# Final-norm gain broadcast moved into the shared SwiGLU helper, earlier opening of the last expert's final accumulators, row-split weight fetches and output stores

A Trainium2 kernel in Tile, reviewed for correctness before it was run.

## The reference

~~~python
import math
import jax, jax.numpy as jnp
from jax import lax
import numpy as np
D_MODEL = 1024
BATCH = 1
SEQ = 512
DEPTH = 1
N_HEADS = 8
HEAD_DIM = D_MODEL // (2 * N_HEADS)
ATTN_WIDTH = N_HEADS * 2 * HEAD_DIM
ROT_DIM = HEAD_DIM // 4
ROPE_THETA = 500000.0
Q_BLOCK = 128
POOL_WINDOWS = (2, 4, 8, 16)
N_POOL_GROUPS = len(POOL_WINDOWS)
POOL_WIDTH = D_MODEL
POOL_GROUP_DIM = POOL_WIDTH // N_POOL_GROUPS
IN_COLS = POOL_WIDTH + 3 * ATTN_WIDTH + 2 * D_MODEL
N_EXPERTS = 16
EC_CAPACITY_FACTOR = 2
D_FF = ((8 * D_MODEL // 3 + 255) // 256) * 256
RMS_EPS = 1e-6
POS_OFFSET_MAX = 1024
kernel_name = "hybrid_pool_diffattn_ec_moe_encoder"
def rms_norm(x, g):
    xf = x.astype(jnp.float32)
    y = xf * lax.rsqrt(jnp.mean(xf * xf, axis=-1, keepdims=True) + RMS_EPS)
    return y.astype(x.dtype) * g
def pool_mixer(u, w_mix, scale):
    B, S, _ = u.shape
    ug = u.reshape(B, S, N_POOL_GROUPS, POOL_GROUP_DIM)
    cs = jnp.cumsum(ug.astype(jnp.float32), axis=1)
    cs = jnp.pad(cs, ((0, 0), (1, 0), (0, 0), (0, 0)))
    t = jnp.arange(S)
    outs = []
    for g, w in enumerate(POOL_WINDOWS):
        lo = jnp.clip(t - w // 2, 0, S)
        hi = jnp.clip(t + w // 2, 0, S)
        csg = cs[:, :, g]
        win = jnp.take(csg, hi, axis=1) - jnp.take(csg, lo, axis=1)
        cnt = (hi - lo).astype(jnp.float32)[None, :, None]
        pooled = (win / cnt).astype(u.dtype) - ug[:, :, g]
        outs.append(jnp.einsum('bsc,cd->bsd', pooled, w_mix[g]))
    return jnp.concatenate(outs, axis=-1) * scale
def rotary(x, pos):
    half = ROT_DIM // 2
    inv = ROPE_THETA ** (-jnp.arange(half, dtype=jnp.float32) * 2.0 / ROT_DIM)
    ang = pos.astype(jnp.float32)[..., None] * inv
    cos = jnp.cos(ang)[:, :, None, None, :]
    sin = jnp.sin(ang)[:, :, None, None, :]
    x1 = x[..., :half].astype(jnp.float32)
    x2 = x[..., half:ROT_DIM].astype(jnp.float32)
    r = jnp.concatenate([x1 * cos - x2 * sin, x2 * cos + x1 * sin], axis=-1).astype(x.dtype)
    return jnp.concatenate([r, x[..., ROT_DIM:]], axis=-1)
def diff_attention(q, k, v, lam):
    B, S = q.shape[:2]
    nb = S // Q_BLOCK
    qb = q.reshape(B, nb, Q_BLOCK, N_HEADS, 2, HEAD_DIM).transpose(1, 0, 2, 3, 4, 5)
    scale = HEAD_DIM ** -0.5
    def one_block(qblk):
        s = jnp.einsum('bqhmd,bkhmd->bhmqk', qblk, k, preferred_element_type=jnp.float32) * scale
        p = jax.nn.softmax(s, axis=-1)
        a = p[:, :, 0] - lam * p[:, :, 1]
        return jnp.einsum('bhqk,bkhe->bqhe', a.astype(v.dtype), v)
    o = lax.map(one_block, qb)
    return o.transpose(1, 0, 2, 3, 4).reshape(B, S, N_HEADS, 2 * HEAD_DIM)
def expert_choice_ffn(h, w_router, w_gate, w_up, w_down):
    B, S, D = h.shape
    cap = EC_CAPACITY_FACTOR * S // N_EXPERTS
    logits = jnp.einsum('bsd,de->bse', h, w_router, preferred_element_type=jnp.float32)
    aff = jax.nn.softmax(logits, axis=-1)
    vals, idx = lax.top_k(aff.transpose(0, 2, 1), cap)
    xs = jax.vmap(lambda hb, ib: hb[ib])(h, idx.reshape(B, -1)).reshape(B, N_EXPERTS, cap, D)
    g = jnp.einsum('becd,edf->becf', xs, w_gate)
    u = jnp.einsum('becd,edf->becf', xs, w_up)
    y = jnp.einsum('becf,efd->becd', jax.nn.silu(g) * u, w_down) * vals[..., None].astype(h.dtype)
    flat = (jnp.arange(B)[:, None, None] * S + idx).reshape(-1)
    out = jax.ops.segment_sum(y.reshape(-1, D), flat, num_segments=B * S)
    return out.reshape(B, S, D)
def setup_inputs(seed: int = 0) -> dict:
    key = jax.random.key(seed)
    ks = jax.random.split(key, 24)
    f32 = jnp.float32
    nrm = lambda k, shape, fan_in: jax.random.normal(k, shape, f32) * (fan_in ** -0.5)
    x = jax.random.normal(ks[0], (BATCH, SEQ, D_MODEL), f32)
    offsets = jax.random.randint(ks[1], (BATCH, 1), 0, POS_OFFSET_MAX, dtype=jnp.int32)
    positions = offsets + jnp.arange(SEQ, dtype=jnp.int32)[None, :]
    return {
        "x": x,
        "positions": positions,
        "g_mix": 1.0 + 0.02 * jax.random.normal(ks[2], (DEPTH, D_MODEL), f32),
        "w_in": nrm(ks[3], (DEPTH, D_MODEL, IN_COLS), D_MODEL),
        "w_pool_mix": nrm(ks[4], (DEPTH, N_POOL_GROUPS, POOL_GROUP_DIM, POOL_GROUP_DIM), POOL_GROUP_DIM),
        "pool_scale": 1.0 + 0.02 * jax.random.normal(ks[5], (DEPTH, POOL_WIDTH), f32),
        "w_pool_out": nrm(ks[6], (DEPTH, POOL_WIDTH, D_MODEL), POOL_WIDTH),
        "lam_q1": 0.1 * jax.random.normal(ks[7], (DEPTH, HEAD_DIM), f32),
        "lam_k1": 0.1 * jax.random.normal(ks[8], (DEPTH, HEAD_DIM), f32),
        "lam_q2": 0.1 * jax.random.normal(ks[9], (DEPTH, HEAD_DIM), f32),
        "lam_k2": 0.1 * jax.random.normal(ks[10], (DEPTH, HEAD_DIM), f32),
        "g_subln": 1.0 + 0.02 * jax.random.normal(ks[11], (DEPTH, 2 * HEAD_DIM), f32),
        "w_attn_out": nrm(ks[12], (DEPTH, ATTN_WIDTH, D_MODEL), ATTN_WIDTH),
        "w_out": nrm(ks[13], (DEPTH, D_MODEL, D_MODEL), D_MODEL),
        "g_ffn": 1.0 + 0.02 * jax.random.normal(ks[14], (DEPTH, D_MODEL), f32),
        "w_router": nrm(ks[15], (DEPTH, D_MODEL, N_EXPERTS), D_MODEL),
        "w_gate": nrm(ks[16], (DEPTH, N_EXPERTS, D_MODEL, D_FF), D_MODEL),
        "w_up": nrm(ks[17], (DEPTH, N_EXPERTS, D_MODEL, D_FF), D_MODEL),
        "w_down": nrm(ks[18], (DEPTH, N_EXPERTS, D_FF, D_MODEL), D_FF),
        "g_final": 1.0 + 0.02 * jax.random.normal(ks[19], (D_MODEL,), f32),
    }
def reference(x, positions, g_mix, w_in, w_pool_mix, pool_scale, w_pool_out, lam_q1, lam_k1,
              lam_q2, lam_k2, g_subln, w_attn_out, w_out, g_ffn, w_router, w_gate, w_up, w_down,
              g_final):
    B, S, _ = x.shape
    c_q = POOL_WIDTH
    c_k = c_q + ATTN_WIDTH
    c_v = c_k + ATTN_WIDTH
    c_gp = c_v + ATTN_WIDTH
    c_ga = c_gp + D_MODEL
    for l in range(DEPTH):
        lam_init = 0.8 - 0.6 * math.exp(-0.3 * l)
        h = rms_norm(x, g_mix[l])
        z = jnp.einsum('bsd,dc->bsc', h, w_in[l])
        u_pool = z[..., :c_q]
        q = z[..., c_q:c_k].reshape(B, S, N_HEADS, 2, HEAD_DIM)
        k = z[..., c_k:c_v].reshape(B, S, N_HEADS, 2, HEAD_DIM)
        v = z[..., c_v:c_gp].reshape(B, S, N_HEADS, 2 * HEAD_DIM)
        gate_pool = jax.nn.sigmoid(z[..., c_gp:c_ga])
        gate_attn = jax.nn.sigmoid(z[..., c_ga:])
        y_pool = jnp.einsum('bsc,cd->bsd', pool_mixer(u_pool, w_pool_mix[l], pool_scale[l]), w_pool_out[l])
        q = rotary(q, positions)
        k = rotary(k, positions)
        lam = (jnp.exp(jnp.sum(lam_q1[l].astype(jnp.float32) * lam_k1[l].astype(jnp.float32)))
               - jnp.exp(jnp.sum(lam_q2[l].astype(jnp.float32) * lam_k2[l].astype(jnp.float32)))
               + lam_init)
        o = diff_attention(q, k, v, lam)
        o = rms_norm(o, g_subln[l]) * (1.0 - lam_init)
        y_attn = jnp.einsum('bsc,cd->bsd', o.reshape(B, S, ATTN_WIDTH), w_attn_out[l])
        merged = gate_pool * y_pool + gate_attn * y_attn
        x = x + jnp.einsum('bsd,de->bse', merged, w_out[l])
        x = x + expert_choice_ffn(rms_norm(x, g_ffn[l]), w_router[l], w_gate[l], w_up[l], w_down[l])
    return rms_norm(x, g_final)
_drawn_inputs = setup_inputs
def setup_inputs(seed=0):
    import zlib
    import numpy as np
    out = dict(_drawn_inputs(seed))
    spreads = {}
    factors = {'g_mix': 2.764,
     'pool_scale': 4.224,
     'lam_k1': 3.179,
     'lam_q2': 6.756,
     'lam_k2': 8.0,
     'g_subln': 4.671,
     'g_ffn': 4.361,
     'g_final': 2.831}
    for name, (base, spread) in spreads.items():
        noise = np.random.default_rng([zlib.crc32(name.encode()), seed]).standard_normal(out[name].shape)
        drawn = base * np.exp(spread * noise) if base else spread * noise
        out[name] = __import__('jax').numpy.asarray(drawn.astype(out[name].dtype))
    for name, factor in factors.items():
        out[name] = (out[name] * factor).astype(out[name].dtype)
    return out
~~~

## The kernel before

This version passed the check below.

Parts that the change does not touch are left out, as marked.

~~~python
import math
from contextlib import ExitStack
import numpy as np
import concourse.bass as bass
import concourse.tile as tile
from concourse import mybir
from concourse.masks import make_identity
F32 = mybir.dt.float32
F32R = mybir.dt.float32r
I32 = mybir.dt.int32
AF = mybir.ActivationFunctionType
ALU = mybir.AluOpType
AX = mybir.AxisListType
PSUM = bass.MemoryType.PSUM
P = 128
S = 512
D = 1024
KT = D // P
NTT = S // P
NH = 8
HD = 64
F = 2816
FH = F // 2
NF = F // P
NFH = NF // 2
NE = 16
CAP = 64
EPS = 1e-6
ROT = 16
LAM_INIT = 0.8 - 0.6 * math.exp(-0.3 * 0)
WINDOWS = (2, 4, 8, 16)
CHUNKS = ((0, 512), (512, 512), (1024, 384))
TWO_PI = 2.0 * math.pi
C1 = 6.28125
C2 = TWO_PI - C1
MAGIC = 1.5 * 2.0 ** 23
PAD = 8
NRAW = 4
CFG = {'wu': 'GVGG',
# ... lines 40 to 47 left out
 'wo': 'G',
 'wq0': 'V',
 'wk0': 'G',
 'wv0': 'G',
 'qL': 'G',
 'ropeS': 'V',
 'radd': 'V',
 'e1': 'A',
 'mixL': 'V',
 'order': 1,
 'ga': ((), (), (), (), (), (), (0, 1), (2, 3, 4)),
 'pool': (2, 2, 2, 1, 1, 0, 0, 0),
 'fills': (1, 0.3, 2, 0.5, 2.5, 1.5, 2, 1, 0.5),
 'tabs': 1}
NS1, NS2 = 4, 3
F2 = 2 * F
EDGE = 8
LOW = 2048
DOWN = 4
Q = 256
NQ = D // Q
PARTS = (((0, 512), (512, 256)), ((768, 512), (1280, 128)))
KS = ([[(0, 3)], [(3, 3)], [(6, 2)]], [[(0, 4)], [(4, 2), (6, 2)]])
JS = ([(0, 3), (3, 4), (7, 4)], [(0, 6), (6, 5)], [(0, 6), (6, 5)], [(0, 4), (4, 4), (8, 2), (10, 1)])
def down_rows(b):
    lo, hi = 11 * b, 11 * (b + 1)
    out = []
    while lo < hi:
        if lo % 2 or hi - lo == 1:
            out.append((lo // 2, lo % 2))
            lo += 1
        else:
            out.append((lo // 2, None))
            lo += 2
    return out
def block_kernel(tc, a, out):
    nc = tc.nc
    V, A, G, T, SP = nc.vector, nc.scalar, nc.gpsimd, nc.tensor, nc.sync
    ctx = ExitStack()
    def pool(name, bufs=1, **kw):
        return tc.tile_pool(name=name, bufs=bufs, reuse_waits="tile", **kw)
    def cols(i, n=P):
        return slice(i * n, (i + 1) * n)
    cst = ctx.enter_context(pool("cst"))
    ident = cst.tile([P, P], F32, name="ident")
    cv = cst.tile([P, 16], F32, name="cv")
    gv = cst.tile([P, 2, KT], F32, name="gv")
    invf, sgn2, ones1 = cv[:, 0:1], cv[:, 1:2], cv[:, 2:3]
    neghalf, halfpi = cv[:, 3:7], cv[:, 7:8]
    def rsqrt(dst, src, tmp, n):
        V.tensor_scalar(tmp, src, 1.0 / n, EPS, op0=ALU.mult, op1=ALU.add)
        G.tensor_tensor(dst, tmp, neghalf[:, 0:dst.shape[-1]], op=ALU.pow)
    def split(dst_h, dst_l, src, eng=None, scale=1.0):
        A.activation(dst_h, src, AF.Copy, scale=scale)
        if isinstance(scale, float):
            (eng or V).tensor_tensor(dst_l, src, dst_h.bitcast(F32), op=ALU.subtract)
        else:
            V.scalar_tensor_tensor(dst_l, src, scale, dst_h.bitcast(F32), op0=ALU.mult, op1=ALU.subtract)
    def mm3(ps, lh, ll, rh, rl, first, last):
        T.matmul(ps, lh, rh, start=first, stop=False)
        T.matmul(ps, lh, rl, start=False, stop=False)
        T.matmul(ps, ll, rh, start=False, stop=last)
    edge_r = ctx.enter_context(pool("edge_r", side="right"))
    edge_r.tile([P, EDGE], F32, name="edge")
# ... lines 112 to 115 left out
    psA_cm = tc.tile_pool(name="psA", bufs=2, space=PSUM, reuse_waits="tile")
    psA = psA_cm.__enter__()
    hT = p1.tile([P, 2, KT, S], F32R, name="hT")
    Ct = p1.tile([P, S], F32, name="Ct")
    St = p1.tile([P, S], F32, name="St")
    rbc = p1.tile([P, S], F32, name="rbc")
    rn = p1.tile([P, NTT], F32, name="rn")
    nlam = p1.tile([P, 1], F32, name="nlam")
    psc = p1.tile([P, KT], F32, name="psc")
    gs = p1.tile([P, 1], F32, name="gs")
    msum = p1.tile([P, KT, S], F32, name="msum")
    def bank(tag):
        return psA.tile([P, S], F32, name=tag, tag=tag)
# ... lines 129 to 135 left out
    def load_next():
        src, n, eng = queue[len(loaded)]
        hl = pair_tile()
        for c0 in range(0, n, S):
            c = slice(c0, c0 + S)
            raw = wraw[nraw[0] % NRAW]
            nraw[0] += 1
            SP.dma_start(raw, src[:, c])
            split(hl[:, 0, c], hl[:, 1, c], raw, eng=eng)
        loaded.append(hl)
    taken = [0]
    def weights(ahead=2):
# ... lines 148 to 151 left out
        return loaded[i]
    def add_w(src, n=D, eng=None):
        queue.append((src, n, eng))
    def acc_k(ps, w, xh, xl):
        for k in range(KT):
# ... lines 157 to 161 left out
    ENG = {"V": V, "G": G}
# ... lines 163 to 167 left out
    GROUPS = (3, 2, 1, 0)
# ... lines 169 to 178 left out
    def plan(h):
        qk_ = [("q", h + 1), ("k", h + 1)] if h + 1 < NH else []
        v_ = [("v", (h + 1) // 2)] if h % 2 == 1 and h + 1 < NH else []
        n0 = sum(CFG["pool"][:h])
        p_ = [("pool", n0 + i) for i in range(CFG["pool"][h])]
# ... lines 184 to 187 left out
    for h in range(NH):
        for kind, i in plan(h):
# ... lines 190 to 196 left out
            elif kind == "pool":
                add_w(a["w_c"][24 + i], eng=cfg("wg"))
                add_w(a["w_pool_out"][i], eng=cfg("wp"))
            else:
                add_w(a["w_c"][32 + i], eng=cfg("wga"))
    for d in range(KT):
# ... lines 203 to 208 left out
    def mo_tile(key):
        mo[key] = p1.tile([P, 2, S], F32R, name="mo", bufs=10)
        return mo[key]
    with pool("st", side="right") as st:
        first = []
        wraw += [wp.tile([P, S], F32, name=f"wraw{i}") for i in range(NRAW)]
        whl += [wp.tile([P, 2, D], F32R, name=f"whl{i}") for i in range(3)]
# ... lines 216 to 221 left out
        def part_w(i, c0, c1):
            raw, hl = first[i]
            c = slice(c0, c1)
            r = raw[c0 // S][:, c0 % S:c0 % S + c1 - c0]
            SP.dma_start(r, queue[i][0][:, c])
            split(hl[:, 0, c], hl[:, 1, c], r)
        def load_x(k):
            xk = st.tile([P, S], F32, name="xk", bufs=5)
            SP.dma_start(xk, a["xT"][k])
            split(hT[:, 0, k], hT[:, 1, k], xk, scale=gv[:, 0, k:k + 1])
        SP.dma_start(gv[:, 0], a["g_mix"])
        part_w(0, 0, P)
        load_x(0)
# ... lines 235 to 241 left out
        for k in range(4, KT):
            load_x(k)
        SP.dma_start(cv, a["consts"])
        load_next()
        sc0 = psA.tile([P, 2, S], F32, name="sc")
# ... lines 247 to 250 left out
        ss = st.tile([P, NTT], F32, name="ss")
        sst = st.tile([P, NTT], F32, name="sst")
        xns = []
        for t in range(NTT):
            xn = st.tile([P, D], F32, name="xn", bufs=4)
            SP.dma_start(xn, a["x"][t])
            xns.append(xn)
        make_identity(nc, ident)
        for t in range(NTT):
            junk = st.tile([P, D], F32, name="junk", bufs=1)
# ... lines 261 to 263 left out
        for t in range(NTT):
            T.transpose(pr[:, cols(t)], rn[:, t:t + 1].to_broadcast([P, P]), ident)
        A.copy(rbc, pr)
        pl_cm = pool("pl", side="right")
        pl = pl_cm.__enter__()
        bd = pl.tile([P, 4, 2, PAD], F32, name="bd")
        SP.dma_start(bd, a["border"])
        SP.dma_start(psc, a["pool_scale"])
        V.tensor_scalar(psc, psc, 0.5, None, op0=ALU.mult)
        pooled = {}
        def windows(g, sc):
            w = WINDOWS[g]
            pooled[g] = pl.tile([P, 2, 2, S], F32R, name="pooled", bufs=2)
            n = S + 2 * PAD
            for j in range(2):
                u = pl.tile([P, n], F32, name="u", bufs=2)
                V.memset(u[:, 0:PAD], 0.0)
                V.memset(u[:, S + PAD:], 0.0)
                V.tensor_tensor(u[:, PAD:S + PAD], sc[:, j], rbc, op=ALU.mult)
                cur, lo, hi, d = u, 0, n, 0
                while (1 << d) < w:
                    nx = pl.tile([P, n], F32, name="sw", bufs=2)
                    if d == 0:
                        V.tensor_tensor(nx[:, 1:n], cur[:, 0:n - 1], cur[:, 1:n], op=ALU.add)
                        lo = 1
                    else:
                        q = 1 << (d - 1)
                        V.tensor_tensor(nx[:, lo + q:hi - q], cur[:, lo:hi - 2 * q], cur[:, lo + 2 * q:hi],
                                        op=ALU.add)
                        lo, hi = lo + q, hi - q
                    cur = nx
                    d += 1
                for b, o in ((0, PAD), (1, S)):
                    V.tensor_tensor(cur[:, o:o + PAD], cur[:, o:o + PAD], bd[:, g, b], op=ALU.mult)
                pq = pl.tile([P, S], F32, name="pq", bufs=2)
# ... lines 299 to 301 left out
        def mix(g):
            wm = weights()
            for c in range(2):
# ... lines 305 to 308 left out
                mt = mo_tile(("mix", 2 * g + c))
                split(mt[:, 0], mt[:, 1], ps, scale=psc[:, 2 * g + c:2 * g + c + 1])
        def tables():
            SP.dma_start(gs, a["g_subln"])
            V.tensor_scalar(gs, gs, (1.0 - LAM_INIT) * 0.5, None, op0=ALU.mult)
            lv = st.tile([P, 4, HD], F32, name="lv")
            for i, n in enumerate(("lam_q1", "lam_k1", "lam_q2", "lam_k2")):
                SP.dma_start(lv[:, i], a[n].to_broadcast([P, HD]))
            lj = st.tile([P, 2, HD], F32, name="lj")
            ls = st.tile([P, 2], F32, name="ls")
# ... lines 319 to 321 left out
            le = st.tile([P, 2], F32, name="le")
            pi, ang, nt, sh, ch = (st.tile([P, S], F32, name="xk", bufs=5) for _ in range(5))
            pi = pi.bitcast(I32)
            SP.dma_start(pi, a["positions"].to_broadcast([P, S]))
            V.tensor_copy(ang, pi)
            V.tensor_scalar(ang, ang, invf, None, op0=ALU.mult)
            V.tensor_scalar(nt, ang, 1.0 / TWO_PI, MAGIC, op0=ALU.mult, op1=ALU.add)
            V.tensor_scalar(nt, nt, -MAGIC, None, op0=ALU.add)
            V.scalar_tensor_tensor(ang, nt, -C1, ang, op0=ALU.mult, op1=ALU.add)
            V.scalar_tensor_tensor(ang, nt, -C2, ang, op0=ALU.mult, op1=ALU.add)
            A.activation(sh, ang, AF.Sin, scale=0.5)
            V.scalar_tensor_tensor(ang, ang, -1.0, ang, op0=ALU.mult, op1=ALU.max)
            A.activation(ch, ang, AF.Sin, scale=-0.5, bias=halfpi)
            A.activation(le, ls, AF.Exp)
            V.scalar_tensor_tensor(nlam, le[:, 1:2], -LAM_INIT, le[:, 0:1], op0=ALU.add, op1=ALU.subtract)
# ... lines 337 to 342 left out
        for g in GROUPS[1:]:
            sc = psA.tile([P, 2, S], F32, name="sc")
# ... lines 345 to 350 left out
        MASK = list(range(8, 16)) + list(range(8)) + list(range(16, 32))
        at_cm = pool("at", side="right")
        scq = psA.tile([P, 2, S], F32, name="sc")
# ... lines 354 to 358 left out
    def rope(ps, kind):
        shf = at.tile([P, S], F32, name="tmp", bufs=2)
        V.stream_shuffle(shf, ps, MASK)
        t1 = at.tile([P, S], F32, name="tmp", bufs=2)
# ... lines 363 to 366 left out
        if kind == "q":
            qx = at.tile([P, 2, S], F32R, name="qx", bufs=2)
            lt = at.tile([P, S], F32R, name="lt", bufs=1)
# ... lines 370 to 374 left out
        hk = at.tile([P, S], F32R, name="hk", bufs=2)
        ky = at.tile([P, 2, S], F32R, name="ky", bufs=2)
# ... lines 377 to 382 left out
    def task(kind, i):
# ... lines 384 to 388 left out
        elif kind == "v":
            ws = (weights(1), weights(1))
            vt = vts[i] = at.tile([P, 2, NTT, 256], F32R, name="vt", bufs=2)
# ... lines 392 to 400 left out
        elif kind in ("pool", "ga"):
# ... lines 402 to 404 left out
            z = p1.tile([P, S], F32, name="gz", bufs=5)
# ... lines 406 to 414 left out
    UNITS = {"q": 4, "k": 4, "v": 8, "pool": 8, "ga": 4}
# ... lines 416 to 421 left out
    def scores(h, qt):
        qx, (hk, ky) = qk["q", h], qk["k", h]
        sc = psA.tile([P, 2, S], F32, name="sc")
# ... lines 425 to 429 left out
        sm = at.tile([P, 8], F32, name="sm", bufs=4)
        V.tensor_reduce(sm[:, 0:2], sc, axis=AX.X, op=ALU.max)
        V.tensor_scalar(sm[:, 2:4], sm[:, 0:2], -0.125, None, op0=ALU.mult)
        e = at.tile([P, 2, S], F32, name="e", bufs=2)
# ... lines 434 to 436 left out
        V.reciprocal(sm[:, 6:8], sm[:, 4:6])
        V.tensor_scalar(sm[:, 7:8], sm[:, 7:8], nlam, None, op0=ALU.mult)
        if CFG["e1"] == "A":
            A.activation(e[:, 1], e[:, 1], AF.Copy, scale=sm[:, 7:8])
        else:
            V.tensor_scalar(e[:, 1], e[:, 1], sm[:, 7:8], None, op0=ALU.mult)
        V.scalar_tensor_tensor(e[:, 0], e[:, 0], sm[:, 6:7], e[:, 1], op0=ALU.mult, op1=ALU.add)
        return e
    def transposes(e, aT, qq):
        tp = bank("at")
        for c in range(NTT):
            T.transpose(tp[:, cols(c)], e[:, 0, cols(c)], ident)
        split(aT[:, 0, :, cols(qq)], aT[:, 1, :, cols(qq)], tp.rearrange("p (c q) -> p c q", c=NTT))
    def values(h, aT, o, hf):
        vt = vts[h // 2]
        po = bank("at")
        for c in range(NTT):
            vs = cols(h % 2)
            mm3(po[:, :256], vt[:, 0, c, vs], vt[:, 1, c, vs], aT[:, 0, c], aT[:, 1, c], c == 0, c == NTT - 1)
        A.copy(o[:, cols(hf, 256)], po[:, :256])
    def subln_stats(o):
        o2 = at.tile([P, S], F32, name="tmp", bufs=2)
        A.activation(o2, o, AF.Square)
        pst = bank("at")
        for t in range(NTT):
            T.matmul(pst[:, t:t + 1], o2[:, cols(t)], ones1, start=True, stop=True)
        rs = at.tile([P, 2, NTT], F32, name="rs", bufs=2)
        rsqrt(rs[:, 0], pst[:, 0:NTT], rs[:, 1], P)
        return rs
    def subln(h, o, rs):
        pr = bank("at")
        for t in range(NTT):
            T.transpose(pr[:, cols(t)], rs[:, 0, t:t + 1].to_broadcast([P, P]), ident)
        V.scalar_tensor_tensor(o, o, gs, pr, op0=ALU.mult, op1=ALU.mult)
        ot = mo_tile(("o", h))
        split(ot[:, 0], ot[:, 1], o)
    prev = None
    for h in range(NH):
        tasks = plan(h)
# ... lines 476 to 485 left out
        o = at.tile([P, S], F32, name="o", bufs=2)
        aTs = [at.tile([P, 2, NTT, 256], F32R, name="aT", bufs=2) for _ in range(2)]
# ... lines 488 to 513 left out
    subln(*prev, rs)
    at_cm.__exit__(None, None, None)
    mg_cm = pool("mg", side="right")
    mgp = mg_cm.__enter__()
    mlow_cm = pool("mlow", side="right")
    mlow = mlow_cm.__enter__()
    late = [mlow.tile([P, 2, S], F32R, name=f"m{d}") for d in (KT - 2, KT - 1)]
    mlow.tile([P, LOW], F32, name="below")
    mg = []
    for d in range(KT):
# ... lines 524 to 526 left out
        t1 = mgp.tile([P, S], F32, name="mt", bufs=2)
        V.scalar_tensor_tensor(t1, gz[d], 1.0, ps, op0=ALU.add, op1=ALU.mult)
        V.tensor_tensor(t1, t1, msum[:, d], op=ALU.add)
        m = late[d - KT + 2] if d >= KT - 2 else mgp.tile([P, 2, S], F32R, name=f"m{d}")
        split(m[:, 0], m[:, 1], t1)
        mg.append(m)
        if d < 3:
            run(task("ga", 5 + d))
    psA_cm.__exit__(None, None, None)
    p1_cm.__exit__(None, None, None)
    po_ = ctx.enter_context(pool("post"))
    x1 = po_.tile([P, NTT, D], F32, name="x1")
    ax = po_.tile([P, F2], F32, name="ax")
    acc = ax[:, :NTT * D].rearrange("p (t d) -> p t d", t=NTT)
    hT2 = ax[:, NTT * D:NTT * D + NFH * P].rearrange("p (j q) -> p j q", j=NFH)
    tie = po_.tile([P, P], F32, name="tie")
    slots = po_.tile([P, 2 * CAP], F32, name="slots")
    wr = po_.tile([P, KT, NE], F32, name="wr")
    aff = po_.tile([P, NTT, NE], F32, name="aff")
    rf = po_.tile([P, NTT], F32, name="rf")
    for t in range(NTT):
        SP.dma_start(acc[:, t], a["x"][t])
    SP.dma_start(tie, a["tie"])
    SP.dma_start(slots, a["slots"])
    SP.dma_start(wr, a["w_router"])
    SP.dma_start(gv[:, 1], a["g_ffn"])
    V.tensor_tensor(wr, wr, gv[:, 1].unsqueeze(2).to_broadcast([P, KT, NE]), op=ALU.mult)
    po_.tile([P, EDGE], F32, name="edge")
    gfr = po_.tile([P, P], F32, name="gfr")
    SP.dma_start(gfr[0:KT], a["g_final"])
    s1 = ctx.enter_context(pool("s1"))
    psM = ctx.enter_context(tc.tile_pool(name="psM", bufs=1, space=PSUM, reuse_waits="tile"))
    def gu():
        return psM.tile([P, S], F32, name="gu", bufs=6)
    def mx():
        return psM.tile([P, S], F32, name="mx", bufs=2)
    rw = ctx.enter_context(pool("rw"))
    def act_tile():
        return rw.tile([P, FH], F32, name="act")
    rk0 = rw.tile([P, NTT, 5], F32, name="rk0")
    pb0 = rw.tile([P, S], F32, name="pb0")
    cmp_ = rw.tile([P, S], F32, name="cmp")
    turn = [0]
    def scratch(n):
        turn[0] = (turn[0] + 1) % 4 if n <= P else 0
        return cmp_[:, turn[0] * P:turn[0] * P + n]
    def count(dst, src, thr, op):
        V.tensor_scalar(scratch(src.shape[-1]), src, thr, None, op0=op, op1=ALU.add, accum_out=dst)
    def ties(dst, src, thr):
        V.scalar_tensor_tensor(scratch(P), src, thr, tie, op0=ALU.is_equal, op1=ALU.mult, accum_out=dst)
    def col(e, t):
        return aff[:, t, e:e + 1]
    def warm(*widths):
        for n in widths:
            tc.keep_in_program_order(T.matmul(gu()[:, :n], ident, x1[:, 0, :n], start=True, stop=True))
    def router(t):
        sm = rw.tile([P, 8], F32, name="smr", bufs=2)
        A.activation(acc[:, t], x1[:, t], AF.Square, accum_out=sm[:, 0:1])
        rsqrt(rf[:, t:t + 1], sm[:, 0:1], sm[:, 1:2], D)
        xt = (act_tile()[:, :D].rearrange("p (k t) -> p k t", k=KT) if t % 2 else hT2)
        for hf in range(2):
            pt = gu()
            for j in range(4):
                T.transpose(pt[:, cols(j)], x1[:, t, cols(4 * hf + j)], ident)
            if t == NTT - 1 and hf == 0:
                warm(256)
            (A.copy if hf == 0 else V.tensor_copy)(xt[:, 4 * hf:4 * hf + 4], pt.rearrange("p (k t) -> p k t", k=4))
        if t == NTT - 1:
            spread0(t - 1)
        pl_ = gu()
        for k in range(KT):
            T.matmul(pl_[:, :NE], xt[:, k], wr[:, k], start=(k == 0), stop=(k == KT - 1))
        if t == NTT - 1:
            warm(384, 384)
        V.tensor_reduce(sm[:, 2:3], pl_[:, :NE], axis=AX.X, op=ALU.max)
        V.scalar_tensor_tensor(sm[:, 3:4], sm[:, 2:3], -1.0, rf[:, t:t + 1], op0=ALU.mult, op1=ALU.mult)
        ex = rw.tile([P, NE], F32, name="ex", bufs=2)
        A.activation(ex, pl_[:, :NE], AF.Exp, bias=sm[:, 3:4], scale=rf[:, t:t + 1], accum_out=sm[:, 4:5])
        V.reciprocal(sm[:, 5:6], sm[:, 4:5])
        V.tensor_scalar(aff[:, t], ex, sm[:, 5:6], None, op0=ALU.mult)
    def spread0(t):
        pb = gu()
        T.transpose(pb[:, :P], col(0, t).to_broadcast([P, P]), ident)
        A.copy(pb0[:, cols(t)], pb[:, :P])
    def rank0(t):
        for i in range(t):
            count(rk0[:, i, t:t + 1], pb0[:, cols(t)], col(0, i), ALU.is_gt)
            count(rk0[:, t, i:i + 1], pb0[:, cols(i)], col(0, t), ALU.is_ge)
        count(rk0[:, t, t:t + 1], pb0[:, cols(t)], col(0, t), ALU.is_gt)
        ties(rk0[:, t, 4:5], pb0[:, cols(t)], col(0, t))
    pw = [[gu() if t < 3 else mx() for _ in range(2)] for t in range(NTT)]
    def out_proj(t, k, w, n):
        mm3(pw[t][n], mg[k][:, 0, cols(t)], mg[k][:, 1, cols(t)], w[:, 0, cols(n, S)], w[:, 1, cols(n, S)],
# ... lines 620 to 626 left out
    for t in range(NTT):
# ... lines 628 to 632 left out
        for n in range(2):
            out_proj(t, KT - 2, w6, n)
            out_proj(t, KT - 1, w7, n)
            V.tensor_tensor(x1[:, t, cols(n, S)], pw[t][n], acc[:, t, cols(n, S)], op=ALU.add)
    router(NTT - 1)
    rank0(NTT - 2)
    spread0(NTT - 1)
    rank0(NTT - 1)
    warm(512, 512, 384)
    mlow_cm.__exit__(None, None, None)
    mg_cm.__exit__(None, None, None)
    wp_cm.__exit__(None, None, None)
    s2 = ctx.enter_context(pool("s2", side="right"))
    mw = ctx.enter_context(pool("mw", side="right"))
    def rank(e):
        pb = mx()
        for t in range(NTT):
            T.transpose(pb[:, cols(t)], col(e, t).to_broadcast([P, P]), ident)
        rk = mw.tile([P, NTT, 5], F32, name="rk", bufs=2)
        V.memset(rk, 0.0)
# ... lines 653 to 658 left out
    def route(e, rk):
        r = mw.tile([P, NTT], F32, name="r", bufs=2)
        V.tensor_reduce(r, rk, axis=AX.X, op=ALU.add)
        gm = mw.tile([P, NTT, CAP], F32, name="gm", bufs=1)
        for t in range(NTT):
            V.tensor_scalar(gm[:, t], slots[:, :CAP], r[:, t:t + 1], rf[:, t:t + 1],
                            op0=ALU.is_equal, op1=ALU.mult)
        px = mx()
        for t in range(NTT):
            for n in range(2):
                T.matmul(px[cols(n, CAP)], gm[:, t], x1[:, t, cols(n, S)], start=(t == 0), stop=(t == NTT - 1))
        xg = mw.tile([P, S], F32, name="y", bufs=2)
        A.copy(xg, px)
        pt = mx()
        for j in range(4):
            T.transpose(pt[:, cols(j)], xg[:, cols(j)], ident)
        xs = mw.tile([P, KT, CAP], F32, name="xs", bufs=1)
        pt = pt.rearrange("p (j n s) -> p n j s", j=4, n=2)
        for n in range(2):
            hs = slice(4 * n, 4 * n + 4)
            V.tensor_tensor(xs[:, hs], pt[:, n], gv[:, 1, hs].unsqueeze(2).to_broadcast([P, 4, CAP]), op=ALU.mult)
        ga = mw.tile([P, NTT, 2 * CAP], F32, name="ga", bufs=1)
        for t in range(NTT):
            V.tensor_scalar(ga[:, t], slots, r[:, t:t + 1], col(e, t), op0=ALU.is_equal, op1=ALU.mult)
        return xs, ga
    def route_v(ga):
        pv = mx()
        for t in range(NTT):
            T.transpose(pv[:, cols(t)], ga[:, t], ident)
        vv = mw.tile([P, S], F32, name="vv", bufs=2)
        V.tensor_copy(vv, pv)
        return vv
    ring = [s1.tile([P, F2], F32, name=f"sl{i}") for i in range(NS1)]
    ring += [s2.tile([P, F2], F32, name=f"sl{i}") for i in range(NS1, NS1 + NS2)]
    nslot = [0]
    def slot():
        i = nslot[0]
        nslot[0] += 1
        if i == len(ring):
            return ax
        return ring[(i - (i > len(ring))) % len(ring)]
    def colpair(ps, n, lhsT, r0, r1, first, last):
        T.matmul(ps[0:CAP, :n], lhsT, r0, start=first, stop=last)
        T.matmul(ps[CAP:, :n], lhsT, r1, start=first, stop=last)
    def silu(act, ps_g, ps_u, chunks):
        for i, (c0, n) in enumerate(chunks):
            A.activation(act[:, c0:c0 + n], ps_g[i][:, :n], AF.Silu)
            V.tensor_tensor(act[:, c0:c0 + n], act[:, c0:c0 + n], ps_u[i][:, :n], op=ALU.mult)
    def turn_act(act, hT2, lo, hi):
        for j0 in range(lo, hi, 4):
            n = min(4, hi - j0)
            pt = mx()
            for j in range(n):
                T.transpose(pt[:, cols(j)], act[:, cols(j0 + j)], ident)
            A.copy(hT2[:, j0:j0 + n], pt[:, :n * P].rearrange("p (j q) -> p j q", j=n))
    cur = route(0, rk0)
    for e in range(NE - 1):
        xs, ga = cur
        proj = []
        for wname in ("w_gate", "w_up"):
            ps = [gu() for _ in CHUNKS]
            for k2 in range(KT // 2):
                wd = slot()
                SP.dma_start(wd, a[wname][e, k2])
                for j in range(2):
                    k, w = 2 * k2 + j, wd[:, j * F:(j + 1) * F]
                    for i, (c0, n) in enumerate(CHUNKS):
                        colpair(ps[i], n, xs[:, k], w[:, c0:c0 + n], w[:, FH + c0:FH + c0 + n],
                                k == 0, k == KT - 1)
            proj.append(ps)
            if wname == "w_gate":
                rk = rank(e + 1)
                vv = route_v(ga)
        cur = route(e + 1, rk)
        act = act_tile()
        silu(act, proj[0], proj[1], CHUNKS)
        turn_act(act, hT2, 0, NFH)
        pd = mx()
        for b in range(DOWN):
            w = slot()
            for p in range(2) if e == 0 else ():
                SP.dma_start(w[:, cols(p, F)], a["w_down"][e, b][:, cols(p, F)])
            if e:
                SP.dma_start(w, a["w_down"][e, b])
            o = 0
            for f, q in down_rows(b):
                half, ft = divmod(f, NFH)
                r = slice(0, S) if q is None else cols(q, 256)
                n = r.stop - r.start
                lhsT = hT2[:, ft, cols(half, CAP)]
                first, last = f == 0, f == NF - 1
                T.matmul(pd[0:CAP, r], lhsT, w[:, o:o + n], start=first, stop=last)
                T.matmul(pd[CAP:, r], lhsT, w[:, o + n:o + 2 * n], start=first, stop=last)
                o += 2 * n
        y = mw.tile([P, S], F32, name="y", bufs=2)
        A.copy(y, pd)
        for t in range(NTT):
            for n in range(2):
                pc = mx()
                r = cols(n, CAP)
                T.matmul(pc, vv[r, cols(t)], y[r], start=True, stop=True)
                c = cols(n, S)
                V.tensor_tensor(acc[:, t, c], (x1 if e == 0 else acc)[:, t, c], pc, op=ALU.add)
    flat = [0]
    def fetch(dst):
        n = dst.shape[-1]
        SP.dma_start(dst, a["w_end"][flat[0]:flat[0] + P * n].rearrange("(p n) -> p n", p=P))
        flat[0] += P * n
    def last_proj(part):
        chunks, ps = PARTS[part], [gu() for _ in PARTS[part]]
        c00, m = chunks[0][0], sum(n for _, n in chunks)
        for group in KS[part]:
            wd = slot()
            o = 0
            for k0, nk in group:
                fetch(wd[:, o:o + 2 * nk * m])
                for k in range(k0, k0 + nk):
                    for i, (c0, n) in enumerate(chunks):
                        r = o + c0 - c00
                        colpair(ps[i], n, xs[:, k], wd[:, r:r + n], wd[:, r + m:r + m + n], k == 0, k == KT - 1)
                    o += 2 * m
        return ps
    xs, ga = cur
    act = act_tile()
    cl = slice(D - Q, D)
    gf = (pb0, cmp_)
    fs = mw.tile([P, 8, NTT], F32, name="fs")
    hot = mw.tile([P, S], F32R, name="hot", tag="ga")
    def down(c, pd, w, i, o):
        j0, nj = JS[c][i]
        fetch(w[:, o:o + 2 * nj * Q])
        for j in range(j0, j0 + nj):
            for h in range(2):
                T.matmul(pd[cols(h, CAP), :Q], hT2[:, j, cols(h, CAP)], w[:, o:o + Q],
                         start=(j == 0), stop=(j == NFH - 1))
                o += Q
        return o
    def parts(pd):
        yh, yl = (mw.tile([P, Q], F32R, name=n) for n in ("yh", "yl"))
        A.activation(yh, pd[:, :Q], AF.Copy, scale=val)
        V.scalar_tensor_tensor(yl, pd[:, :Q], val, yh.bitcast(F32), op0=ALU.mult, op1=ALU.subtract)
        return yh, yl
    def scatter(c, y):
        r = cols(c, Q)
        for p in range(2):
            pc = gu()
            ts = slice(2 * p, 2 * p + 2)
            for i in range(2):
                for k in range(2):
                    T.matmul(pc[:, cols(i, Q)], hot[:, cols(2 * p + i)], y[k], start=(k == 0), stop=(k == 1))
            V.tensor_tensor(acc[:, ts, r], acc[:, ts, r], pc.rearrange("p (t c) -> p t c", t=2), op=ALU.add)
            for t in range(2 * p, 2 * p + 2):
                A.activation(x1[:, t, r], acc[:, t, r], AF.Square, accum_out=fs[:, c, t:t + 1])
                V.tensor_tensor(acc[:, t, r], acc[:, t, r], gf[c // 2][:, cols(c % 2, Q)], op=ALU.mult)
    with tc.manual_schedule(engines={e_.engine for e_ in (T, A, V, G)}):
        pg = last_proj(0)
        vv = route_v(ga)
        val = fs[:, 7, 0:1]
        V.tensor_reduce(val, vv, axis=AX.X, op=ALU.add)
        V.tensor_scalar(hot, vv, 0.0, None, op0=ALU.is_gt)
        pu = last_proj(0)
        silu(act, pg, pu, PARTS[0])
        pg = last_proj(1)
        turn_act(act, hT2, 0, 6)
        for n in range(2):
            pf = mx()
            for j in range(4):
                k = 4 * n + j
                T.matmul(pf[:, cols(j)], ident[0:KT, k:k + 1].to_broadcast([KT, P]), gfr[0:KT], start=True, stop=True)
            V.tensor_scalar(gf[n], pf, math.sqrt(D), None, op0=ALU.mult)
        fin = [gu(), gu(), mx(), mx()]
        for t in range(NTT):
            T.matmul(fin[t][:, :Q], ident, acc[:, t, cl], start=True, stop=False)
        pu = last_proj(1)
        silu(act, pg, pu, PARTS[1])
        pds = [gu() for _ in range(2)]
        y = None
        for c in range(NQ):
            w = slot()
            o = down(c, pds[c % 2], w, 0, 0)
            if c == 0:
                for j0, n in ((6, 4), (10, 1)):
                    pt = gu()
                    for j in range(n):
                        T.transpose(pt[:, cols(j)], act[:, cols(j0 + j)], ident)
                    A.copy(hT2[:, j0:j0 + n], pt[:, :n * P].rearrange("p (j q) -> p j q", j=n))
            else:
                scatter(c - 1, y)
            for i in range(1, len(JS[c])):
                o = down(c, pds[c % 2], w, i, o)
            if c < NQ - 1:
                y = parts(pds[c % 2])
        V.tensor_tensor(fs[:, 4], fs[:, 0], fs[:, 1], op=ALU.add)
        V.scalar_tensor_tensor(fs[:, 4], fs[:, 4], D * EPS, fs[:, 2], op0=ALU.add, op1=ALU.add)
        y = mw.tile([P, S], F32, name="y", bufs=2)[:, :Q]
        A.copy(y, pds[(NQ - 1) % 2][:, :Q])
        for t in range(NTT):
            T.matmul(fin[t][:, :Q], vv[:, cols(t)], y, start=False, stop=True)
            A.activation(x1[:, t, cl], fin[t][:, :Q], AF.Square, accum_out=fs[:, 3, t:t + 1])
        def sc(t):
            return fs[:, 6, t:t + 1]
        def power(t):
            V.tensor_tensor(fs[:, 5, t:t + 1], fs[:, 4, t:t + 1], fs[:, 3, t:t + 1], op=ALU.add)
            G.tensor_tensor(sc(t), fs[:, 5, t:t + 1], neghalf[:, 0:1], op=ALU.pow)
        def front(t):
            if t % 2:
                A.activation(acc[:, t, :D - Q], acc[:, t, :D - Q], AF.Copy, scale=sc(t))
            else:
                V.tensor_scalar(acc[:, t, :D - Q], acc[:, t, :D - Q], sc(t), None, op0=ALU.mult)
        def back(t):
            V.scalar_tensor_tensor(acc[:, t, cl], fin[t][:, :Q], sc(t), gf[1][:, Q:], op0=ALU.mult, op1=ALU.mult)
        power(0)
        power(1)
        front(0)
        SP.dma_start(out[0, :, :D - Q], acc[:, 0, :D - Q])
        front(1)
        power(2)
        back(0)
        SP.dma_start(out[0, :, cl], acc[:, 0, cl])
        power(3)
        back(1)
        SP.dma_start(out[1], acc[:, 1])
        front(2)
        front(3)
        back(2)
        SP.dma_start(out[2], acc[:, 2])
        back(3)
        SP.dma_start(out[3], acc[:, 3])
    ctx.close()
def _shape_constants():
    p = np.arange(P)
    d = p % HD
    half = ROT // 2
    inv = 500000.0 ** (-np.arange(half) * 2.0 / ROT)
    cv = np.zeros((P, 16), np.float32)
    cv[:, 0] = np.where(d < ROT, inv[d % half], 0)
    cv[:, 1] = np.where(d < half, -2.0, np.where(d < ROT, 2.0, 0.0))
    cv[:, 2] = 1.0
    cv[:, 3:7] = -0.5
    cv[:, 7] = math.pi / 2
    t = np.arange(S)
    border = np.ones((4, 2, PAD), np.float32)
    for g, w in enumerate(WINDOWS):
        cnt = np.clip(t + w // 2, 0, S) - np.clip(t - w // 2, 0, S)
        r = np.float32(w) / cnt.astype(np.float32)
        border[g, 0], border[g, 1] = r[:PAD], r[S - PAD:]
    border = np.broadcast_to(border, (P,) + border.shape).copy()
    tie = (p[None, :] < p[:, None]).astype(np.float32)
    slots = np.broadcast_to(np.concatenate([np.arange(CAP)] * 2).astype(np.float32), (P, 2 * CAP)).copy()
    return {"consts": cv, "border": border, "tie": tie, "slots": slots}
def down_blocks(w):
    w = w.reshape(-1, NF, P, 2, 2, 256)
    rows = []
    for b in range(DOWN):
        for f, q in down_rows(b):
            r = w[:, f] if q is None else w[:, f, :, :, q:q + 1]
            rows.append(r.reshape(r.shape[0], P, -1))
    return np.concatenate(rows, axis=2).reshape(-1, P, DOWN, F2).transpose(0, 2, 1, 3)
def end_blocks(gate, up, down):
    out = []
    for chunks, groups in zip(PARTS, KS):
        c0, m = chunks[0][0], sum(n for _, n in chunks)
        for w in (gate, up):
            w = w.reshape(KT, P, 2, FH)[..., c0:c0 + m].transpose(1, 0, 2, 3)
            out += [w[:, k0:k0 + nk] for group in groups for k0, nk in group]
    w = down.reshape(2, NFH, P, NQ, Q).transpose(3, 2, 1, 0, 4)
    out += [w[c][:, j0:j0 + nj] for c in range(NQ) for j0, nj in JS[c]]
    return np.concatenate([o.reshape(-1) for o in out])
def _layout(i):
# ... lines 928 to 934 left out
    def pairs(w):
        w = w.reshape(NE, KT // 2, 2, P, F)[:NE - 1]
        return w.transpose(0, 1, 3, 2, 4).reshape(NE - 1, KT // 2, P, F2)
    return {
        "x": x.reshape(NTT, P, D),
# ... lines 940 to 954 left out
        "g_ffn": pk(i["g_ffn"]),
        "w_router": i["w_router"].reshape(KT, P, NE).transpose(1, 0, 2),
        "w_gate": pairs(i["w_gate"]),
        "w_up": pairs(i["w_up"]),
        "w_down": down_blocks(i["w_down"].reshape(NE, NF, P, D)[:NE - 1]),
        "w_end": end_blocks(*(i[n].reshape(NE, -1)[NE - 1] for n in ("w_gate", "w_up", "w_down"))),
        "g_final": i["g_final"].reshape(KT, P),
    }
def kernel(**inputs):
# ... lines 964 to 966 left out
    ins.update(_shape_constants())
    nc = _bacc.Bacc("TRN2", target_bir_lowering=False, num_devices=1, dynamic_dma_scratch_size=2048)
    arrays, aps = {}, {}
    for name, v in ins.items():
        v = np.ascontiguousarray(v)
        arrays[f"in_{name}_dram"] = v
        aps[name] = nc.dram_tensor(f"in_{name}_dram", v.shape, mybir.dt.from_np(v.dtype), kind="ExternalInput").ap()
    out = nc.dram_tensor("out_0_dram", (NTT, P, D), F32, kind="ExternalOutput").ap()
# ... lines 975 to 979 left out
~~~

## The change

The change takes work off the tail of the last expert. The broadcast of g_final into `gf` moves next to the activation step of the next-to-last expert, and the identity matmuls that open the `fin` accumulators move up behind the first gate projection. Transposes of the last expert then use the `gu` banks, because `fin` now holds the `mx` banks longer. The last down-projection weights arrive in row pieces, and the first output row block is stored in a different split so its store starts sooner.

~~~diff
--- before.py
+++ after.py
@@ -65,8 +65,9 @@
 LOW = 2048
 DOWN = 4
 Q = 256
 NQ = D // Q
+ROWS = (8, 8, 112)
 PARTS = (((0, 512), (512, 256)), ((768, 512), (1280, 128)))
 KS = ([[(0, 3)], [(3, 3)], [(6, 2)]], [[(0, 4)], [(4, 2), (6, 2)]])
 JS = ([(0, 3), (3, 4), (7, 4)], [(0, 6), (6, 5)], [(0, 6), (6, 5)], [(0, 4), (4, 4), (8, 2), (10, 1)])
 def down_rows(b):
@@ -700,8 +701,16 @@
     def colpair(ps, n, lhsT, r0, r1, first, last):
         T.matmul(ps[0:CAP, :n], lhsT, r0, start=first, stop=last)
         T.matmul(ps[CAP:, :n], lhsT, r1, start=first, stop=last)
     def silu(act, ps_g, ps_u, chunks):
+        if e == NE - 2:
+            for n in range(2):
+                pf = mx()
+                for j in range(4):
+                    k = 4 * n + j
+                    T.matmul(pf[:, cols(j)], ident[0:KT, k:k + 1].to_broadcast([KT, P]), gfr[0:KT],
+                             start=True, stop=True)
+                V.tensor_scalar(gf[n], pf, math.sqrt(D), None, op0=ALU.mult)
         for i, (c0, n) in enumerate(chunks):
             A.activation(act[:, c0:c0 + n], ps_g[i][:, :n], AF.Silu)
             V.tensor_tensor(act[:, c0:c0 + n], act[:, c0:c0 + n], ps_u[i][:, :n], op=ALU.mult)
     def turn_act(act, hT2, lo, hi):
@@ -710,8 +719,9 @@
             pt = mx()
             for j in range(n):
                 T.transpose(pt[:, cols(j)], act[:, cols(j0 + j)], ident)
             A.copy(hT2[:, j0:j0 + n], pt[:, :n * P].rearrange("p (j q) -> p j q", j=n))
+    gf = (pb0, cmp_)
     cur = route(0, rk0)
     for e in range(NE - 1):
         xs, ga = cur
         proj = []
@@ -759,11 +769,15 @@
                 T.matmul(pc, vv[r, cols(t)], y[r], start=True, stop=True)
                 c = cols(n, S)
                 V.tensor_tensor(acc[:, t, c], (x1 if e == 0 else acc)[:, t, c], pc, op=ALU.add)
     flat = [0]
-    def fetch(dst):
+    def fetch(dst, rows=(P,)):
         n = dst.shape[-1]
-        SP.dma_start(dst, a["w_end"][flat[0]:flat[0] + P * n].rearrange("(p n) -> p n", p=P))
+        src = a["w_end"][flat[0]:flat[0] + P * n].rearrange("(p n) -> p n", p=P)
+        r0 = 0
+        for r in rows:
+            SP.dma_start(dst[r0:r0 + r], src[r0:r0 + r])
+            r0 += r
         flat[0] += P * n
     def last_proj(part):
         chunks, ps = PARTS[part], [gu() for _ in PARTS[part]]
         c00, m = chunks[0][0], sum(n for _, n in chunks)
@@ -780,14 +794,18 @@
         return ps
     xs, ga = cur
     act = act_tile()
     cl = slice(D - Q, D)
-    gf = (pb0, cmp_)
     fs = mw.tile([P, 8, NTT], F32, name="fs")
     hot = mw.tile([P, S], F32R, name="hot", tag="ga")
+    def turn(j0, n):
+        pt = gu()
+        for j in range(n):
+            T.transpose(pt[:, cols(j)], act[:, cols(j0 + j)], ident)
+        A.copy(hT2[:, j0:j0 + n], pt[:, :n * P].rearrange("p (j q) -> p j q", j=n))
     def down(c, pd, w, i, o):
         j0, nj = JS[c][i]
-        fetch(w[:, o:o + 2 * nj * Q])
+        fetch(w[:, o:o + 2 * nj * Q], ROWS if c == NQ - 1 else (P,))
         for j in range(j0, j0 + nj):
             for h in range(2):
                 T.matmul(pd[cols(h, CAP), :Q], hT2[:, j, cols(h, CAP)], w[:, o:o + Q],
                          start=(j == 0), stop=(j == NFH - 1))
@@ -812,37 +830,29 @@
                 V.tensor_tensor(acc[:, t, r], acc[:, t, r], gf[c // 2][:, cols(c % 2, Q)], op=ALU.mult)
     with tc.manual_schedule(engines={e_.engine for e_ in (T, A, V, G)}):
         pg = last_proj(0)
         vv = route_v(ga)
+        fin = [gu(), gu(), mx(), mx()]
+        for t in range(NTT):
+            T.matmul(fin[t][:, :Q], ident, acc[:, t, cl], start=True, stop=False)
         val = fs[:, 7, 0:1]
         V.tensor_reduce(val, vv, axis=AX.X, op=ALU.add)
         V.tensor_scalar(hot, vv, 0.0, None, op0=ALU.is_gt)
         pu = last_proj(0)
         silu(act, pg, pu, PARTS[0])
         pg = last_proj(1)
-        turn_act(act, hT2, 0, 6)
-        for n in range(2):
-            pf = mx()
-            for j in range(4):
-                k = 4 * n + j
-                T.matmul(pf[:, cols(j)], ident[0:KT, k:k + 1].to_broadcast([KT, P]), gfr[0:KT], start=True, stop=True)
-            V.tensor_scalar(gf[n], pf, math.sqrt(D), None, op0=ALU.mult)
-        fin = [gu(), gu(), mx(), mx()]
-        for t in range(NTT):
-            T.matmul(fin[t][:, :Q], ident, acc[:, t, cl], start=True, stop=False)
+        turn(0, 4)
+        turn(4, 2)
         pu = last_proj(1)
         silu(act, pg, pu, PARTS[1])
         pds = [gu() for _ in range(2)]
         y = None
         for c in range(NQ):
             w = slot()
             o = down(c, pds[c % 2], w, 0, 0)
             if c == 0:
-                for j0, n in ((6, 4), (10, 1)):
-                    pt = gu()
-                    for j in range(n):
-                        T.transpose(pt[:, cols(j)], act[:, cols(j0 + j)], ident)
-                    A.copy(hT2[:, j0:j0 + n], pt[:, :n * P].rearrange("p (j q) -> p j q", j=n))
+                turn(6, 4)
+                turn(10, 1)
             else:
                 scatter(c - 1, y)
             for i in range(1, len(JS[c])):
                 o = down(c, pds[c % 2], w, i, o)
@@ -859,23 +869,24 @@
             return fs[:, 6, t:t + 1]
         def power(t):
             V.tensor_tensor(fs[:, 5, t:t + 1], fs[:, 4, t:t + 1], fs[:, 3, t:t + 1], op=ALU.add)
             G.tensor_tensor(sc(t), fs[:, 5, t:t + 1], neghalf[:, 0:1], op=ALU.pow)
-        def front(t):
+        def front(t, lo=0, hi=D - Q):
             if t % 2:
-                A.activation(acc[:, t, :D - Q], acc[:, t, :D - Q], AF.Copy, scale=sc(t))
+                A.activation(acc[:, t, lo:hi], acc[:, t, lo:hi], AF.Copy, scale=sc(t))
             else:
-                V.tensor_scalar(acc[:, t, :D - Q], acc[:, t, :D - Q], sc(t), None, op0=ALU.mult)
+                V.tensor_scalar(acc[:, t, lo:hi], acc[:, t, lo:hi], sc(t), None, op0=ALU.mult)
         def back(t):
             V.scalar_tensor_tensor(acc[:, t, cl], fin[t][:, :Q], sc(t), gf[1][:, Q:], op0=ALU.mult, op1=ALU.mult)
         power(0)
         power(1)
-        front(0)
-        SP.dma_start(out[0, :, :D - Q], acc[:, 0, :D - Q])
+        front(0, 0, Q)
+        SP.dma_start(out[0, :, :Q], acc[:, 0, :Q])
+        front(0, Q)
         front(1)
         power(2)
         back(0)
-        SP.dma_start(out[0, :, cl], acc[:, 0, cl])
+        SP.dma_start(out[0, :, Q:], acc[:, 0, Q:])
         power(3)
         back(1)
         SP.dma_start(out[1], acc[:, 1])
         front(2)
~~~

## The check

The check is the build for the chip, then a run in the instruction-level simulator with its race detector on. The run must end, and the outputs must be finite and agree with the reference within bounds. The ways it can end:

A. it passes
B. a data race: two accesses to the same memory (SBUF, PSUM or DRAM) that nothing orders, a PSUM bank conflict among them
C. a semaphore race: a wait that different increments can meet, or an increment or clear that is not ordered with a wait and can change what the wait sees
D. deadlock or hang: instructions wait on each other for ever, whether the build finds the cycle, the simulator stops, or the run times out
E. NaN or inf turns up in an output or on the way
F. wrong values: finite, but they differ from the reference by more than the check allows
G. a read of memory that was never written or still holds another tile's data, or an access out of bounds
H. the build refuses the kernel: no space, an operand or instruction that the hardware rules do not allow, or a check of the builder such as low-precision accumulation
I. the chip stops the program with an error

## The review, before the run

**PSUM tag `mx` (two slots) in the last expert.** This is the highest risk, because the change lengthens the life of two tiles that fill the tag. `fin = [gu(), gu(), mx(), mx()]` now stands directly after `route_v(ga)`. The opening matmuls write `fin[2]` and `fin[3]` there, so both `mx` slots are taken. They stay taken until `back(2)` and `back(3)`, the last readers. No `mx()` may be first written between those points.

- `turn_act` used `mx()`. The last expert now calls `turn`, which uses `gu()`, so that is closed.
- `scatter` uses `gu()`, and `pds` uses `gu()`. Both are closed.
- `route_v` takes its `mx` tile before `fin` and frees it after `V.tensor_copy(vv, pv)`. That is closed.
- `silu` now contains `pf = mx()` under `if e == NE - 2`, and it is called twice after `fin` is opened.

**Value of `e` in those two calls.** `silu` has no parameter or local named `e`; it reads the variable of `block_kernel`. The loop is `for e in range(NE - 1)`, so the last value is 14, and `NE - 2` is 14. Python keeps the loop variable after the loop. Nothing between the loop and the `manual_schedule` block assigns `e`: the set comprehension uses `e_`, and `rank`, `route` and `col` take their own parameter. The guard is therefore true three times: in loop trip 14, in `silu(act, pg, pu, PARTS[0])` and in `silu(act, pg, pu, PARTS[1])`.

**Consequence, counted.** In trip 14 the two `pf` tiles rotate normally. In the `PARTS[0]` call the first `pf` needs an `mx` slot while 2 of 2 belong to `fin[2]` and `fin[3]`.

Their release needs the closing `T.matmul(fin[t][:, :Q], vv[:, cols(t)], y, start=False, stop=True)` and then `back(2)` or `back(3)`. All of these come later in program order, and T and V are under the manual schedule. T would wait at the `pf` matmul for an instruction behind it in its own stream.

Reordering could not break the cycle. `back` reads `gf[1]`, which the repeated block rewrites from `pf`, so `back` depends on `pf` and `pf` depends on the slot `back` frees. First writes within a tag also follow code order, so `pf` cannot go ahead of `fin`. The slot allocator should report this when the kernel is built.

**`gu` (six slots).** `pg` 2, `fin` 2 and `pu` 2 make six. `silu` on `PARTS[0]` then frees four. `pg` of part 1 takes two, the two `turn` tiles pass through, and `pu` takes two. `pds` follows after `silu` on `PARTS[1]`. Apart from the guard this balances.

**`gf` storage.** `pb0` is last read by `rank0`. `cmp_` is last written by `rank(15)`, which is issued in trip 14 before `silu`. The `gf` write follows it with tracked dependencies, so the hoist in trip 14 is safe. `gf` is bound before the first call of `silu`.

**Early `fin` matmuls.** They read `acc[:, t, cl]`, whose last writer is the trip-14 accumulation. `scatter(c)` runs only for c = 0 to 2 and touches columns 0 to 767, so it does not alter those columns. Each `fin` tile has its own bank, and its group runs from `start=True` to the closing `stop=True` with no other start in that bank. Values are unchanged.

**`fetch` rows.** `ROWS` sums to 128. The slices `dst[r0:r0 + r]` and `src[r0:r0 + r]` match, and `flat` advances once by `P * n`. Every row is written before the matmuls that read it.

**Output of row block 0.** `front(0, 0, Q)` and `front(0, Q)` cover columns 0 to 767, and `back(0)` covers 768 to 1023. The two stores cover 0 to 255 and 256 to 1023, each after its writers. No gap and no overlap.

**Numerics and dtypes.** The gain broadcast uses the same operands as before, so repeating it would give identical values.

The place that deserves the least trust is the guard in `silu`, whose condition still holds during the last expert.

A 2%, B 1%, C 0%, D 94%, E 0%, F 1%, G 1%, H 1%, I 0%.

Forecast: D.

## The result

The version deadlocked.

~~~text
DeadlockException: Deadlock detected!
Tile mx_8726 (needed by I-8727, InstMatmult from kernel.py::710) is waiting for a slot of tag 'mx' (without tag= or offset=, a tile's tag is its name) of pool 'psM' (bufs=2); all of that tag's slots are held by mx_8681, mx_8682.
If the tiles on a line above must be live at the same time, raise bufs= for their tag or give some of them another tag.
  line 986, in kernel: with tile.TileContext(nc) as tc:
~~~

## The repair

A later version passed the same check. Against the failing version:

~~~diff
--- before.py
+++ after.py
@@ -696,26 +696,18 @@
         i = nslot[0]
         nslot[0] += 1
         if i == len(ring):
             return ax
         return ring[(i - (i > len(ring))) % len(ring)]
     def colpair(ps, n, lhsT, r0, r1, first, last):
         T.matmul(ps[0:CAP, :n], lhsT, r0, start=first, stop=last)
         T.matmul(ps[CAP:, :n], lhsT, r1, start=first, stop=last)
     def silu(act, ps_g, ps_u, chunks):
-        if e == NE - 2:
-            for n in range(2):
-                pf = mx()
-                for j in range(4):
-                    k = 4 * n + j
-                    T.matmul(pf[:, cols(j)], ident[0:KT, k:k + 1].to_broadcast([KT, P]), gfr[0:KT],
-                             start=True, stop=True)
-                V.tensor_scalar(gf[n], pf, math.sqrt(D), None, op0=ALU.mult)
         for i, (c0, n) in enumerate(chunks):
             A.activation(act[:, c0:c0 + n], ps_g[i][:, :n], AF.Silu)
             V.tensor_tensor(act[:, c0:c0 + n], act[:, c0:c0 + n], ps_u[i][:, :n], op=ALU.mult)
     def turn_act(act, hT2, lo, hi):
         for j0 in range(lo, hi, 4):
             n = min(4, hi - j0)
             pt = mx()
             for j in range(n):
                 T.transpose(pt[:, cols(j)], act[:, cols(j0 + j)], ident)
@@ -734,18 +726,26 @@
                     k, w = 2 * k2 + j, wd[:, j * F:(j + 1) * F]
                     for i, (c0, n) in enumerate(CHUNKS):
                         colpair(ps[i], n, xs[:, k], w[:, c0:c0 + n], w[:, FH + c0:FH + c0 + n],
                                 k == 0, k == KT - 1)
             proj.append(ps)
             if wname == "w_gate":
                 rk = rank(e + 1)
                 vv = route_v(ga)
         cur = route(e + 1, rk)
+        if e == NE - 2:
+            for n in range(2):
+                pf = mx()
+                for j in range(4):
+                    k = 4 * n + j
+                    T.matmul(pf[:, cols(j)], ident[0:KT, k:k + 1].to_broadcast([KT, P]), gfr[0:KT],
+                             start=True, stop=True)
+                V.tensor_scalar(gf[n], pf, math.sqrt(D), None, op0=ALU.mult)
         act = act_tile()
         silu(act, proj[0], proj[1], CHUNKS)
         turn_act(act, hT2, 0, NFH)
         pd = mx()
         for b in range(DOWN):
             w = slot()
             for p in range(2) if e == 0 else ():
                 SP.dma_start(w[:, cols(p, F)], a["w_down"][e, b][:, cols(p, F)])
             if e:
~~~

## Which parts matter

Each of these was run through the same check:

- only the part of the repair at lines 705 to 712 (from `if e == NE - 2:`) of the failing version: gave wrong values ("output 0 (1, 512, 1024): relative error 9.976e-01 (under 2e-2 is asked for); farthest at (0, 482, 855): -0.0 for -13.028294563293457")
- only the part of the repair at lines 743 to 743 (from `act = act_tile()`) of the failing version: deadlocked, as before

## Why

The fault is the guard `if e == NE - 2:` inside `silu`. `silu` takes no `e`; it reads the variable of `block_kernel`. The last trip of `for e in range(NE - 1):` leaves `e` at 14, nothing visible rebinds it, and `NE - 2` is 14. So the guard holds in trip 14, as wanted, and again in `silu(act, pg, pu, PARTS[0])` and `silu(act, pg, pu, PARTS[1])` of the last expert. Each call asks for two `pf = mx()` tiles.

In code order the holders come first. `fin = [gu(), gu(), mx(), mx()]` stands after `vv = route_v(ga)`, and its opening matmuls take both slots of `mx`. The waiter follows: the `pf` matmul in the `PARTS[0]` call. The instructions that would free the slots come last: the closing matmul with `stop=True`, then `back(2)` and `back(3)`. The waiter therefore needs a slot whose release lies behind it, in a section under `tc.manual_schedule` that includes T and V. `back` also reads `gf[1]`, which the repeated block writes.

The numbers fit, if one counter numbers tiles and instructions alike:

- mx_8681 and mx_8682 are consecutive, as the last two tiles of `fin` are.
- Four opening matmuls take 8683 to 8686, and the two V instructions take 8687 and 8688.
- `last_proj(0)` makes two `gu` tiles (8689, 8690), three fetches and 8 × 2 × 2 = 32 matmuls, ending at 8725.
- The next are mx_8726 and I-8727, the first `pf` and its first matmul. Line 710 is that `T.matmul`.

The repair deletes the block from `silu` (lines 705 to 712) and writes it once in the expert loop before `act = act_tile()`, where the same test is true in one trip only and `fin` does not yet exist.

The part runs separate the two halves. The deletion alone ended the deadlock but gave wrong values, since nothing then writes the gain into `gf`. Its buffers `pb0` and `cmp_` keep earlier ranking data. The reported -0.0 at column 855 fits a zero left in `cmp_`, which `back` uses as the gain there, though the run does not print it. The insertion alone deadlocked as before, because the guarded block in `silu` still ran. So the deletion cures the deadlock and the insertion keeps the result right; this is a cure, not a silenced check.

The earlier `fin`, `turn` on `gu`, the `ROWS` fetches and the split stores are untouched by the repair and passed with it. By the code, the guard in `silu` would have deadlocked at the `PARTS[1]` call even with `fin` in its old place (not run).

The tool's hint to raise `bufs=` does not fit: `gu` has six and `mx` two, one 2 KiB bank each, and the Trainium skill's "PSUM — Partial Sum Buffer" page gives eight banks. Passing `silu` an explicit flag from trip 14 only should also work (not run).

## On a chip

No program reaches a chip, because the tool raises the exception at `with tile.TileContext(nc) as tc:` in the build. If `pf` were forced into a bank of `fin` by hand (not run), its `start=True` matmuls would overwrite the open partial sum and clear the bank's accumulate bits; that the chip reports no error for this rests on the Trainium skill's page "PSUM — Partial Sum Buffer".

## The review in hindsight

The review was right in letter, cause and place. The deciding step was to ask what `e` holds outside the loop: "the last value is 14, and `NE - 2` is 14. Python keeps the loop variable after the loop." From there it counted the guard as true three times.

The second step was to list every request for `mx` between the opening of `fin` and `back(3)`. That closed `turn`, `scatter` and `pds` as users of `gu` and left only the `pf` tiles in `silu`. It named the `PARTS[0]` call as the first to stick and "2 of 2" slots as held by `fin[2]` and `fin[3]`; the tile numbers in the message count out to exactly that call.

It also argued that reordering could not help, through `back` reading `gf[1]`. Its clearing of the `fetch` rows, the early `fin` matmuls and the output split is borne out by the repaired version, which keeps them all and passes. No real flaw shows.

## What to carry to other kernels

When code moves into a nested helper that reads a loop variable of the enclosing function, list every call of the helper, including those after the loop, and write down the variable's value at each. A Python loop variable keeps its last value, so a "last trip" test stays true afterwards. When a change makes tiles of a tag live longer, list every request for that tag up to their last reader, including requests inside helpers, and compare with `bufs`. Removing a misplaced block can end a deadlock and still leave its results unwritten, so check that its work is done somewhere.
